# A change to a kernel

A Trainium2 kernel in raw Bass. Each change is traced through the code before it is run; then its result is given, and at the end why.

## The inputs

From the reference program:

~~~python
D_MODEL = 1024
BATCH = 1
SEQ = 512
DEPTH = 2
CHUNK = 64
Q_BLOCK = 128
PLE_DIM = 256
D_FF = 2816
CONV_DIM = 512
CONV_GROUPS = 8
CONV_K = 3
N_HEADS = 8
NOPE_DIM = 128
ROPE_DIM = 64
V_DIM = 128
Q_LORA = 384
KV_LORA = 256
ROPE_THETA = 10000.0
EPS = 1e-6
QK_DIM = NOPE_DIM + ROPE_DIM
ATTN_SCALE = QK_DIM ** -0.5
IN_SPLITS = (CONV_DIM, CONV_DIM, CONV_DIM, Q_LORA, KV_LORA, ROPE_DIM, D_MODEL, D_MODEL)
IN_COLS = sum(IN_SPLITS)
DEPTH_2 = 1
D_RNN = D_MODEL // 2
RNN_BLOCKS = 8
RNN_BLOCK = D_RNN // RNN_BLOCKS
CONV_WIDTH = 4
LRU_C = 8.0
HEAD_DIM = 64
N_KV = 2
REP = N_HEADS // N_KV
D_ATT = N_HEADS * HEAD_DIM
CMP_LEN = 32
CMP_STRIDE = 16
CMP_HIDDEN = 256
SLC_BLOCK = 64
SLC_TOPK = 16
WINDOW = 512
Q_BLOCK_2 = 64
D_FF_2 = 4 * D_MODEL
NEG = -1e30
FORCED = 1e4
_drawn_inputs = setup_inputs
def setup_inputs(seed=0):
    out = dict(first_inputs(seed))
    for name, value in second_inputs(seed + 1).items():
        if name != "x":
            out[name + "_2"] = value
    return out
def setup_inputs(seed=0):
    import zlib
    import numpy as np
    out = dict(_drawn_inputs(seed))
    spreads = {}
    factors = {'q_norm': 8.0,
     'kv_norm': 5.792,
     'ple_norm': 4.188,
     'lru_ba_2': 55.245,
     'lru_bx_2': 26.533,
     'cmp_pos_k_2': 8.0}
    for name, (base, spread) in spreads.items():
        noise = np.random.default_rng([zlib.crc32(name.encode()), seed]).standard_normal(out[name].shape)
        drawn = base * np.exp(spread * noise) if base else spread * noise
        out[name] = __import__('jax').numpy.asarray(drawn.astype(out[name].dtype))
    for name, factor in factors.items():
        out[name] = (out[name] * factor).astype(out[name].dtype)
    return out
~~~

## The kernel

This version passes the check below. Parts that the changes do not touch are left out, as marked.

~~~python
import numpy as np
import concourse.bass as bass
from concourse import mybir
from contextlib import ExitStack
F32 = mybir.dt.float32
F32R = mybir.dt.float32r
I32 = mybir.dt.int32
ALU = mybir.AluOpType
ACT = mybir.ActivationFunctionType
AX = mybir.AxisListType.X
P = 128
S = 512
D = 1024
KD = D // P
# ... lines 15 to 21 left out
EPS = 1e-6
# ... lines 23 to 50 left out
FF2_TILES = 4 * D // P
# ... lines 52 to 94 left out
def build(nc, I, out_t):
    ctx = ExitStack()
    with ctx:
        def sem(name):
            return ctx.enter_context(nc.semaphore(name))
# ... lines 100 to 102 left out
            return ctx.enter_context(nc.psum_tensor(name, shape, F32))
        base = [-(-nc.sbuf_base // 32) * 32]
        def place(name, cols, dt=F32, at=None):
            o = base[0] if at is None else at
            t = nc.alloc_sbuf_tensor_at(name, [P, cols], dt, offset=o)
            if at is None:
                base[0] += -(-cols * 4 // 32) * 32
            return t, o
        def tiles(t):
            return lambda i: t[:, i * S:(i + 1) * S]
        raw, _ = place("raw", RING * KD * P)
        w_hi, _ = place("w_hi", RING * KD * P, F32R)
        w_lo, _ = place("w_lo", RING * KD * P, F32R)
        h_t, _ = place("h", KD * S)
        u_hi_t, u_at = place("u_hi", KD * S, F32R)
        u_lo_t, _ = place("u_lo", KD * S, F32R)
        a_hi_t, a_at = place("a_hi", 9 * S, F32R)
        a_lo_t, _ = place("a_lo", 9 * S, F32R)
        gate_t, g_at = place("gate", 2 * KD * S)
        merged_t, _ = place("merged", 2 * KD * S, F32R, at=g_at)
        ux_t, _ = place("ux", 2 * KD * S, at=u_at)
        ax_t, _ = place("ax", 18 * S, at=a_at)
        work_t, _ = place("work", 16 * S)
        sq_t, _ = place("sq", S)
        acc_t, _ = place("acc", S)
        rs_t, _ = place("rs", S)
        cs_t, _ = place("rope_table", S)
        ones, _ = place("ones", P)
        ident, _ = place("ident", P)
        fold, _ = place("fold", P)
        ident_r, _ = place("ident_r", P, F32R)
        cmask_r, _ = place("chunk_mask_r", P, F32R)
        vec, _ = place("vec", N_VEC)
        stat_t, _ = place("row_stats", 72)
        mod_t, _ = place("mod", 48)
        col2, _ = place("col2", N_COL2)
        modc, _ = place("mod_cols", 32)
        h, u_hi, u_lo, a_hi, a_lo = map(tiles, (h_t, u_hi_t, u_lo_t, a_hi_t, a_lo_t))
        gate, ux, ax, work = map(tiles, (gate_t, ux_t, ax_t, work_t))
        sq, acc, rs, cs = sq_t[:, :], acc_t[:, :], rs_t[:, :], cs_t[:, :]
        vec0 = modc[:, 0:KD]
        small2 = stat_t[:, 32:64]
        eps_t = small2[:, 28:29]
        cmask = work(2)[:, 0:P]
        merged_hi = lambda m: merged_t[:, 2 * m * S:(2 * m + 1) * S]
        merged_lo = lambda m: merged_t[:, (2 * m + 1) * S:(2 * m + 2) * S]
        def wt(t, slot, n, k=None):
            o = slot.pos * KD * P
            return t[:, o:o + n * P] if k is None else t[:, o + k * P:o + (k + 1) * P]
        c_b = gate_t[:, ADA_BATCH * D:(ADA_BATCH + 1) * D]
        c_th = gate_t[:, (ADA_BATCH + 1) * D:(ADA_BATCH + 2) * D]
        proj = ps("proj", [P, RING, S])
        sc = ps("sc", [P, 2, S])
        tr = ps("tr", [P, S])
        ot = ps("ot", [P, S])
        raw_in = [sem(f"raw_in{p}") for p in range(RING)]
        w_hi_ready = sem("w_hi_ready")
        w_lo_ready = sem("w_lo_ready")
        slot_done = sem("slot_done")
        slot_read = sem("slot_read")
        b2_in, w1_in, w2_in = sem("b2_in"), sem("w1_in"), sem("w2_in")
        mods_ready, hf_ready, tmp_ready = sem("mods_ready"), sem("hf_ready"), sem("tmp_ready")
        xf_ready, rg_done, rg_tanh, la_ready = sem("xf_ready"), sem("rg_done"), sem("rg_tanh"), sem("la_ready")
        decay_ready, v2_ready, ix_ready, sqrt_ready = (sem(n) for n in ("decay_ready", "v2_ready", "ix_ready", "sqrt_ready"))
        gel_sq, gel_in, gel_tanh, rnn_ready = sem("gel_sq"), sem("gel_in"), sem("gel_tanh"), sem("rnn_ready")
        x_built, hid_in, hid_tanh, hid_ready = (sem(n) for n in ("x_built", "hid_in", "hid_tanh", "hid_ready"))
        hid_turned, hid_cols = sem("hid_turned"), sem("hid_cols")
        kv_cmp_done, kv_cmp_ready = sem("kv_cmp_done"), sem("kv_cmp_ready")
        g_tanh, g_turned, g_cols, g_ready = sem("g_tanh"), sem("g_turned"), sem("g_cols"), sem("g_ready")
        v2_turned, v2_copied, bias_step, bias_ready = (sem(n) for n in ("v2_turned", "v2_copied", "bias_step", "bias_ready"))
        dist_ready, hid_part = sem("dist_ready"), sem("hid_part")
        q_ready, cs_done, cs_exp, pc_step, pc_ready = (sem(n) for n in ("q_ready", "cs_done", "cs_exp", "pc_step", "pc_ready"))
# ... lines 175 to 181 stand in the diff
        relu_sq, h_out = sem("relu_sq"), sem("h_out")
        x_in = [sem(f"x_in{i}") for i in range(4)]
        vec0_in, const_in, col2_in, vec_in, p_in, ada_in = (
            sem(n) for n in ("vec0_in", "const_in", "col2_in", "vec_in", "p_in", "ada_in"))
        sqs_ready, comb_ready, sh_ready = sem("sqs_ready"), sem("comb_ready"), sem("sh_ready")
        consts_ready = sem("consts_ready")
        start_step = sem("start_step")
        pos_ready, sin_ready, c_tanh, lam_exp = (sem(n) for n in ("pos_ready", "sin_ready", "c_tanh", "lam_exp"))
        u_hi_ready, u_ready = sem("u_hi_ready"), sem("u_ready")
        sq_ready, sum_ready = sem("sq_ready"), sem("sum_ready")
        stat_done, rms_ready, rs_ready = sem("stat_done"), sem("rms_ready"), sem("rs_ready")
        tanh_ready, sil_ready, act_ready = sem("tanh_ready"), sem("sil_ready"), sem("act_ready")
        a_hi_ready, a_lo_ready = sem("a_hi_ready"), sem("a_lo_ready")
        ada_done = sem("ada_done")
        c_in, silu_ready, ada_sum = sem("c_in"), sem("silu_ready"), sem("ada_sum")
        lora_sq, lora_stat, lora_rms, lora_rs = (sem(n) for n in ("lora_sq", "lora_stat", "lora_rms", "lora_rs"))
        lora_norm, lora_hi, lora_ready = sem("lora_norm"), sem("lora_hi"), sem("lora_ready")
        kr_rope, kr_fold, kr_ready = sem("kr_rope"), sem("kr_fold"), sem("kr_ready")
        z_step, conv_y, conv_hi, conv_ready = sem("z_step"), sem("conv_y"), sem("conv_hi"), sem("conv_ready")
        gate_tanh = sem("gate_tanh")
        v_turned, v_ready = sem("v_turned"), sem("v_ready")
# ... lines 203 to 209 stand in the diff
        def norm_no(layer, e):
            return 4 * layer + e + 1
        ADDS = KD - 1
        LAYER_SUMS = 3 * KD + 2 * ADDS
        sums_x = lambda layer: ADDS + LAYER_SUMS * layer
        sums_done = lambda layer, e: sums_x(layer) + KD * (e + 1)
        sums_2 = lambda n: sums_x(DEPTH) + ADDS * (n - 9)
        sqs = lambda m: work(4 + m)
        sqs_gained = lambda m: ax(2 + m) if m < KD - 1 else ax(11)
        L2 = DEPTH
        xr, gr = (lambda j: ax(j)), (lambda j: ax(4 + j))
        KC, VC, KS, VS, KW, VW = (ax(8 + i) for i in range(6))
        q2 = lambda j: ax(14 + j)
        rms8 = ax(17)
        POST = 5
        gT = acc
        w1 = lambda kv, kt: gate_t[:, (kv * CMP_K + kt) * 2 * P:(kv * CMP_K + kt + 1) * 2 * P]
        pos2 = lambda kv: sq_t[:, 384 + 32 * kv:416 + 32 * kv]
        w2k = lambda m: sq_t[:, m * P:(m + 1) * P]
        w2v = lambda m: sq_t[:, 256 + 64 * m:320 + 64 * m]
        blocks = work_t[:, 14 * S:14 * S + CMP_K * 62]
        hid_x, hid_t = ax(8)[0:62, :], ax(9)[0:62, :]
        hid_c = acc[:, 0:248]
        hid = lambda kv, m: hid_c[:, (2 * kv + m) * 62:(2 * kv + m + 1) * 62]
        kcmp = cs_t[:, 0:N_CMP]
        vcmp = cs_t[0:N_CMP, 64:192]
        gcols = cs_t[:, 192:288]
        bias_c = ux_t[:, 8 * S:8 * S + HEADS * QT * N_CMP]
        vn_s, vn_w = ux(14), ux(15)
        pt_b = lambda par, k: work(8 + k) if par == 0 else gate(k)
        qbuf, p_c, pt_c = ux(10), ux_t[:, 12 * S:12 * S + QT * N_CMP], ux(13)
        @block.sync
        def _(sp):
            def load(slot, src):
                sp.wait_ge(w_lo_ready, slot.free)
                sp.dma_start(wt(raw, slot, slot.tiles), src).then_inc(raw_in[slot.pos], 16)
            sp.dma_start(work(0).bitcast(I32), I["positions"].partition_broadcast(P)).then_inc(const_in, 16)
            sp.dma_start(stat_t[:, 0:2], I["rope_consts"]).then_inc(const_in, 16)
            sp.dma_start(vec0, I["vec0"]).then_inc(vec0_in, 16)
            load(Slot(0, 0), I["first_slots"][0])
            for i in range(4):
                at = slice(2 * i * S, 2 * (i + 1) * S)
                sp.dma_start(h_t[:, at], I["x_t"][:, at]).then_inc(x_in[i], 16)
            def loads(layer, name, n, src, per=1):
                s0 = STAGE[name]
                if n > RING:
                    with sp.Fori(0, n // RING) as it:
                        for j in range(RING):
                            load(Slot(layer, s0 + j, it, RING), src(it * RING + j))
                else:
                    for j in range(n):
                        load(Slot(layer, s0 + j), src(j))
            def ffn(layer, f):
                name = f"ffn{f + 1}"
                for g, ft in enumerate(FF_GROUPS):
                    f0 = sum(FF_GROUPS[:g])
                    up_w = lambda i: I["ffn_gu"][f, layer, 2 * f0 + i]
                    first = (2 if g == 0 else 1) * RING if g < 2 else 0
                    for i in range(1 if f == 0 and g == 0 else 0, first):
                        load(Slot(layer, STAGE[f"{name}_up{g}"] + i), up_w(i))
                    if g < 2:
                        b = layer * 4 + f * 2 + g
                        if g == 0:
                            sp.wait_ge(slot_read, Slot(layer, STAGE[f"{name}_up0"]).done - 1)
                            sp.wait_ge(slot_done, Slot(layer, STAGE[f"{name}_up0"]).done - 1)
                            sp.dma_start(c_b, I["c_row"].partition_broadcast(P)).then_inc(c_in, 16)
                        sp.wait_ge(ada_done, b + 1)
                        sp.dma_start(gate_t[:, 0:ADA_BATCH * D], I["ada"][b]).then_inc(ada_in, 16)
                    with sp.Fori(0, 2 * ft // RING - first // RING) as it:
                        for j in range(RING):
                            load(Slot(layer, STAGE[f"{name}_up{g}"] + first + j, it, RING), up_w(first + it * RING + j))
                    if f == 0 and g == 0:
# ... lines 282 to 316 left out
            sp.wait_ge(stat_done, 10)
# ... lines 318 to 335 left out
        def _(pool):
# ... lines 337 to 340 left out
            pool.memset(eps_t[:, :], EPS).then_inc(consts_ready, 1)
# ... lines 342 to 405 left out
            for m in range(POST, KD):
                pool.tensor_tensor(gate(m), gate(m), rs, ALU.mult).then_inc(y_timed_pool, 1)
# ... lines 408 to 410 left out
        def _(act):
# ... lines 412 to 420 left out
            def rms(n, src=ot, width=D):
                act.wait_ge(stat_done, n + 1)
# ... lines 423 to 471 left out
            def core(layer, hd, slots):
# ... lines 473 to 488 left out
                act.activation(u_hi_t[:, bass.ds(hd * S, S)], ot[:, :], ACT.Copy).then_inc(o_hi_ready, 1)
            def copy_pt(n, qt):
                act.wait_ge(t_done, n * QT + QT - qt)
                dst = work_t[:, 11 * S:15 * S].rearrange("p (k s) -> p k s", s=S)[:, 0:qt + 1, qt * P:(qt + 1) * P]
                act.activation(dst, tr[:, 0:(qt + 1) * P].rearrange("p (k s) -> p k s", s=P), ACT.Copy)\
                   .then_inc(pt_ready, 1)
            with act.Fori(0, DEPTH) as layer:
# ... lines 496 to 504 left out
                for j in range(12):
                    split_hi(Slot(layer, s0 + j + AHEAD))
                    if j == 0:
                        act.wait_ge(lora_stat, 2 * layer + 1)
                        act.activation(work(11), ot[:, :], ACT.Sqrt, scale=1.0 / Q_LORA, bias=eps_t[:, 0:1])\
                           .then_inc(lora_rms, 1)
                        act.wait_ge(lora_stat, 2 * layer + 2)
                        act.activation(work(13), tr[:, :], ACT.Sqrt, scale=1.0 / KV_LORA, bias=eps_t[:, 0:1])\
# ... lines 513 to 522 left out
                        split_hi(Slot(layer, s0 + j + AHEAD, it, RING))
                        act.wait_ge(slot_read, Slot(layer, s0 + j, it, RING).done)
                        act.activation(gate_t[:, bass.ds((it * RING + j) * S, S)], work(13 + j % 2), ACT.Tanh,
                                       scale=0.5).then_inc(gate_tanh, 1)
                repeat(act, s0, 4, RING, gates)
                s0 = STAGE["heads"]
                for j in range(4):
                    split_hi(Slot(layer, s0 + j + AHEAD))
                exp(layer * HEADS, 3)
                exp(layer * HEADS, 2)
                def heads(it):
                    for q in range(2):
                        last = isinstance(it, int) and q == 1
                        slots = [Slot(layer, s0 + 4 * (q + 1) + j + AHEAD + (24 if isinstance(it, int) else 0),
                                      0 if isinstance(it, int) else it, 8) for j in range(4)]
                        core(layer, 2 * it + q, None if last else slots)
                with act.Fori(0, HEADS // 2 - 1) as it:
                    heads(it)
                heads(HEADS // 2 - 1)
                s0 = STAGE["branch_out"]
                for m in range(KD):
                    split_hi(Slot(layer, s0 + 2 * m + AHEAD))
                    split_hi(Slot(layer, s0 + 2 * m + 1 + AHEAD))
                    act.wait_ge(mg_ready, KD * layer + m + 1)
                    act.activation(merged_hi(m), work(4 + m % 2), ACT.Copy).then_inc(mg_hi, 1)
                s0 = STAGE["mix_out"]
                for m in range(KD):
                    split_hi(Slot(layer, s0 + m + AHEAD))
                    prep_hi(norm_no(layer, 1), m, vec[:, V_FFN2:], Slot(layer, s0 + m))
                ffn(layer, 1, 2)
                act.wait_ge(p_in, 16 * (layer + 1))
                act.wait_ge(slot_read, Slot(layer, STAGE["ple"]).done - 1)
                act.activation(a_hi_t[:, 0:2 * S], work_t[:, 12 * S:14 * S], ACT.Copy).then_inc(p_hi_ready, 1)
                s0 = STAGE["ple"]
                gain = lambda m: vec[:, V_NEXT + m:V_NEXT + m + 1]
                def square(m):
                    act.wait_ge(ple_step, KD * layer + m + 1)
                    act.activation(sqs(m), h(m), ACT.Square).then_inc(sqs_ready, 1)
                    act.activation(sqs_gained(m), h(m), ACT.Square, scale=gain(m)).then_inc(sqs_ready, 1)
                for m in range(KD):
                    end = m == KD - 1
                    if m == 0:
                        split_hi(Slot(layer, s0 + AHEAD))
                        split_hi(Slot(layer, s0 + AHEAD + 1))
                        rms(norm_no(layer, 2))
                        split_hi(Slot(layer, s0 + AHEAD + 2))
                    elif 1 < m < KD - 1:
                        split_hi(Slot(layer, s0 + 2 * m + AHEAD))
                    act.wait_ge(slot_read, Slot(layer, s0 + 2 * m).done)
                    act.activation(gate(m), work(m % 2), ACT.Tanh, scale=0.5).then_inc(ple_tanh, 1)
                    if m:
                        split_hi(Slot(layer, s0 + 2 * m + (0 if end else 1) + AHEAD))
                    if 0 < m < KD - 1:
                        square(m - 1)
                next_hi = lambda m: act.activation(u_hi(m), h(m), ACT.Copy, scale=gain(m)).then_inc(u_hi_ready, 1)
                next_hi(0)
                square(KD - 2)
                next_hi(1)
                square(KD - 1)
                split_hi(Slot(layer, LAYER_SLOTS + 1))
                for m in range(2, KD):
                    next_hi(m)
            def ahead(s):
                if s + AHEAD < B2_SLOTS:
                    split_hi(Slot(L2, s + AHEAD))
            def shifted(n, sh):
                for m in range(KD + 1):
                    if m < KD:
                        act.activation(work(2 + m), acc, ACT.Copy, scale=mod_t[:, sh + m:sh + m + 1]).then_inc(sh_ready, 1)
                    if m:
                        act.wait_ge(tmp_ready, KD * (n == 11) + m)
                        act.activation(u_hi(m - 1), work(1 + m), ACT.Copy).then_inc(u_hi_ready, 1)
            act.wait_ge(comb_ready, 2)
            act.activation(acc, rs, ACT.Sqrt, scale=1.0 / D).then_inc(rms_ready, 1)
            act.wait_ge(rms_ready, 9)
            shifted(9, 0)
            act.activation(rms8, ot[:, :], ACT.Sqrt, scale=1.0 / D, bias=eps_t[:, 0:1]).then_inc(rms_ready, 1)
            for s in range(IN2):
                ahead(s)
                if s == 2:
                    act.wait_ge(pos_ready, 2)
                    act.activation(small2[:, 8:12], small2[:, 8:12], ACT.Exp, scale=-1.0).then_inc(lam_exp, 1)
                if 5 <= s <= 8:
                    j = s - 5
                    act.wait_ge(mods_ready, 1)
                    act.wait_ge(rg_done, j + 1)
                    act.activation(work(6 + j), sc[:, 0, :], ACT.Tanh, scale=0.5, bias=small2[:, 20 + j:21 + j]).then_inc(rg_tanh, 1)
                    act.activation(work(10 + j), sc[:, 1, :], ACT.Tanh, scale=0.5, bias=small2[:, 24 + j:25 + j]).then_inc(rg_tanh, 1)
                if 7 <= s <= 10:
                    j = s - 7
                    act.wait_ge(la_ready, j + 1)
                    if j >= 2:
                        act.wait_ge(v2_ready, j - 1)
                    act.activation(work(14 + j % 2), work(6 + j), ACT.Exp, scale=2.0).then_inc(decay_ready, 1)
                    act.activation(xr(j), work(6 + j), ACT.Exp).then_inc(decay_ready, 1)
                    act.wait_ge(decay_ready, 3 * j + 2)
                    act.activation(work(6 + j), work(6 + j), ACT.Tanh, scale=-1.0).then_inc(decay_ready, 1)
                if s == 12:
                    for j in range(4):
                        act.wait_ge(v2_ready, j + 1)
                        act.activation(work(6 + j), work(6 + j), ACT.Sqrt).then_inc(sqrt_ready, 1)
                if s == 15:
                    act.wait_ge(slot_read, Slot(L2, 14).done)
                    act.activation(gT, gT, ACT.Tanh, scale=0.5).then_inc(g_tanh, 1)
                if 13 <= s <= 16:
                    j = s - 13
                    act.wait_ge(ix_ready, 4)
                    act.activation(work(2 + j), gr(j), ACT.Square).then_inc(gel_sq, 1)
                if 14 <= s <= 17:
                    j = s - 14
                    act.wait_ge(gel_in, j + 1)
                    act.activation(work(2 + j), work(2 + j), ACT.Tanh, scale=0.7978845608028654).then_inc(gel_tanh, 1)
                if s == 17:
                    act.wait_ge(hid_in, 1)
                    act.activation(hid_t, hid_t, ACT.Tanh, scale=0.7978845608028654).then_inc(hid_tanh, 1)
            act.wait_ge(dist_ready, 2)
            act.wait_ge(slot_done, Slot(L2, IN2 - 1).done)
            for n in range(HEADS):
                head = 4 * (n % 2) + n // 2
                bc = bias_c[:, head * QT * N_CMP:(head + 1) * QT * N_CMP]
                act.activation(bc, work(0)[:, 0:QT * N_CMP], ACT.Copy, scale=-SLOPES[head]).then_inc(bias_ready, 1)
                act.activation(u_hi(head), work(1), ACT.Copy, scale=-SLOPES[head]).then_inc(bias_ready, 1)
            def copy_pt2(n, par, qt):
                for br, bank in enumerate((tr[:, :], proj[:, 3, :])):
                    act.wait_ge(t2_done, 2 * (n * QT + QT - 1 - qt) + br + 1)
                    to = pt_b(par, 0) if br else work(4)
                    dst = bass.AP(to.tensor, to.offset + qt * P, [to.ap[0], (S, qt + 1), (1, P)])
                    act.activation(dst, bank[:, 0:(qt + 1) * P].rearrange("p (k s) -> p k s", s=P), ACT.Copy).then_inc(pt2_ready, 1)
            def exp_2(n, qt):
                w, q = (qt + 1) * P, qt % 2
                act.wait_ge(nmax2, n * QT + QT - qt)
                for br, bank in enumerate((sc, proj)):
                    act.activation(work(2 * br + q)[:, 0:w], bank[:, q, 0:w], ACT.Exp,
                                   bias=stat_t[:, 8 + 2 * q + br:9 + 2 * q + br],
                                   accum_out=stat_t[:, 12 + 2 * q + br:13 + 2 * q + br]).then_inc(exp2, 1)
            def enter2(n):
                exp_2(n, 3)
                act.wait_ge(cs_sub, n + 1)
                act.activation(p_c, p_c, ACT.Exp).then_inc(cs_exp, 1)
                exp_2(n, 2)
            def core2(j, par, last):
                n = 2 * j + par
                copy_pt2(n, par, 3)
                exp_2(n, 1)
                copy_pt2(n, par, 2)
                exp_2(n, 0)
                act.wait_ge(tc_done, n + 2)
                act.activation(pt_c[0:N_CMP, :], proj[0:N_CMP, 2, :], ACT.Copy).then_inc(ptc_ready, 1)
                copy_pt2(n, par, 1)
                copy_pt2(n, par, 0)
# ... lines 673 to 681 left out
            for k in range(KD):
# ... lines 683 to 687 left out
                act.activation(work(k), gr(k) if k < 4 else work(8 + k), ACT.Square).then_inc(mix_sq, 1)
            for i in range(2):
                act.wait_ge(mix_stat, i + 1)
                act.activation(work(8 + i), sc[:, i, :], ACT.Sqrt, scale=1.0 / 512, bias=eps_t[:, 0:1]).then_inc(mix_rms, 1)
            for k in range(KD):
                act.wait_ge(mix_norm, k + 1)
# ... lines 694 to 699 left out
            act.wait_ge(comb_ready, 3)
            act.activation(sq, rs, ACT.Sqrt, scale=1.0 / D).then_inc(rms_ready, 1)
# ... lines 702 to 704 left out
            act.wait_ge(comb_ready, 5)
            act.activation(acc, rs, ACT.Sqrt, scale=1.0 / D).then_inc(rms_ready, 1)
# ... lines 707 to 728 left out
        def _(pe):
# ... lines 730 to 745 left out
            def stat(n, done):
                pe.wait_ge(sum_ready, done)
                pe.matmul(ot[:, :], ones[:, :], acc, start=True, stop=True).then_inc(stat_done, 1)
# ... lines 749 to 778 left out
            def turn(n, qt):
# ... lines 780 to 784 left out
                for k in range(qt + 1):
                    mm = pe.transpose(tr[:, k * P:(k + 1) * P], work(9 + qt % 2)[:, k * P:(k + 1) * P], ident[:, :])
                mm.then_inc(t_done, 1)
            def enter(layer, hd, q):
# ... lines 789 to 795 left out
                for t in range(QT):
                    mm = pe.transpose(tr[:, t * P:(t + 1) * P], work(6)[:, t * P:(t + 1) * P], ident[:, :])
                mm.then_inc(v_turned, 1)
            def core(layer, hd, q, slots):
# ... lines 800 to 817 left out
                for k in range(QT):
                    mm = pe.matmul(ot[:, k * P:S], work(7 + q)[:, k * P:(k + 1) * P], work(11 + k)[:, k * P:S],
                                   start=k == 0, stop=True, skip_group_check=True)
                mm.then_inc(o_done, 1)
            with pe.Fori(0, DEPTH) as layer:
# ... lines 823 to 828 left out
                for j in range(5):
                    pe.wait_ge(lora_sq, 5 * layer + j + 1)
                    bank = ot if j < 3 else tr
# ... lines 832 to 864 left out
                slot_mm(Slot(layer, s0), lambda k: (merged_hi(k), merged_lo(k)),
                        lambda k: pe.wait_ge(merged_ready, KD * layer + k + 1))
# ... lines 867 to 878 left out
            pe.matmul(tr[:, :], ones[:, :], sq, start=True, stop=True).then_inc(stat_done, 1)
            for s in range(IN2):
# ... lines 881 to 890 left out
                if s in (14, 16):
# ... lines 892 to 894 left out
                    for kt in range(CMP_K):
                        mm = pe.matmul(ot[0:62, kv * 2 * P:(kv + 1) * 2 * P], blocks[:, kt * 62:(kt + 1) * 62], w1(kv, kt),
                                       start=kt == 0, stop=kt == CMP_K - 1)
                    mm.then_inc(hid_part, 1)
                if s == 16:
                    pe.wait_ge(g_tanh, 1)
                    for t in range(QT):
                        mm = pe.transpose(tr[:, t * P:(t + 1) * P], gT[:, t * P:(t + 1) * P], ident[:, :])
# ... lines 903 to 910 left out
            for i in range(4):
                mm = pe.transpose(tr[:, i * 62:(i + 1) * 62], hid_x[:, i * P:(i + 1) * P], ident[0:62, 0:62])
# ... lines 913 to 932 left out
            def turn2(n, qt):
                i = n * QT + QT - 1 - qt
                for br, bank in enumerate((tr[:, :], proj[:, 3, :])):
# ... lines 936 to 948 left out
            def values(par, pt, vn):
                for k in range(QT):
                    mm = pe.matmul(ot[half(par), k * P:S], vn[:, k * P + 64 * par:k * P + 64 * par + 64], pt(k)[:, k * P:S],
# ... lines 952 to 956 left out
            def core2(j, par, first, last):
# ... lines 958 to 978 left out
                pe.matmul(ot[half(par), :], vcmp[:, half(par)], pt_c[0:N_CMP, :], start=True, stop=True)
# ... lines 980 to 992 left out
            for k in range(KD):
                pe.wait_ge(mix_sq, k + 1)
                mm = pe.matmul(sc[:, k // 4, :], ones[:, :], work(k), start=k % 4 == 0, stop=k % 4 == 3)
                if k % 4 == 3:
                    mm.then_inc(mix_stat, 1)
# ... lines 998 to 1000 left out
            for m in range(KD):
                pe.wait_ge(sqs_ready, 6 * KD + m + 1)
                mm = pe.matmul(ot[:, :], ones[:, :], ax(8 + m), start=m == 0, stop=m == KD - 1)
            mm.then_inc(stat_done, 1)
# ... lines 1005 to 1014 left out
        def _(dve):
# ... lines 1016 to 1028 left out
            def inv_rms(n):
                dve.wait_ge(rms_ready, n + 1)
                dve.reciprocal(rs, acc).then_inc(rs_ready, 1)
            def normed(slot, dst, n):
                dve.wait_ge(rs_ready, n + 1)
                dve.wait_ge(slot_done, slot.done)
                return dve.tensor_tensor(dst, proj[:, slot.pos, :], rs, ALU.mult)
# ... lines 1036 to 1062 left out
            def ffn(layer, f, e):
# ... lines 1064 to 1066 left out
                for g, ft in enumerate(FF_GROUPS):
# ... lines 1068 to 1101 left out
                    if g < 2:
                        for m in range(KD):
# ... lines 1104 to 1108 left out
                            if m < ADA_BATCH:
                                w = gate_t[:, m * D:(m + 1) * D]
# ... lines 1111 to 1148 left out
            def enter(n, q):
# ... lines 1150 to 1152 left out
                dve.tensor_copy(work(7 + q), tr[:, :]).then_inc(v_ready, 1)
                row_norm(n, 3)
                row_norm(n, 2)
            def core(layer, hd, q, slots, ahead):
# ... lines 1157 to 1173 left out
                dve.tensor_tensor(u_lo_t[:, at], ot[:, :], u_hi_t[:, at].bitcast(F32), ALU.subtract).then_inc(o_ready, 1)
            with dve.Fori(0, DEPTH) as layer:
# ... lines 1176 to 1239 left out
                        normed(Slot(layer, s0 + j, it, RING), work(13 + j % 2), norm_no(layer, 0)).then_inc(slot_read, 1)
                repeat(dve, s0, 4, RING, gates)
                s0 = STAGE["heads"]
                for j in range(4):
                    split_lo(Slot(layer, s0 + j + AHEAD))
                    head_evac(Slot(layer, s0 + j), j, 0)
                enter(layer * HEADS, 0)
                def heads(it):
                    end = isinstance(it, int)
                    for q in range(2):
                        o = s0 + 4 * (q + 1) + (24 if end else 0)
                        r = 0 if end else it
                        slots = [Slot(layer, o + j, r, 8) for j in range(4)]
                        ahead = [Slot(layer, o + j + AHEAD, r, 8) for j in range(4)]
                        core(layer, 2 * it + q, q, None if end and q else slots, ahead)
                with dve.Fori(0, HEADS // 2 - 1) as it:
                    heads(it)
                heads(HEADS // 2 - 1)
                s0 = STAGE["branch_out"]
                for m in range(KD):
                    q = m % 2
                    for br in range(2):
                        slot = Slot(layer, s0 + 2 * m + br)
                        split_lo(Slot(layer, s0 + 2 * m + br + AHEAD))
                        dve.wait_ge(gate_tanh, 16 * (layer + 1) + 2)
                        dve.wait_ge(slot_done, slot.done)
                        dve.scalar_tensor_tensor(work(2 * q + br), gate(2 * m + br), 1.0, proj[:, slot.pos, :], ALU.add,
                                                 ALU.mult).then_inc(slot_read, 1)
                    dve.wait_ge(slot_read, slot.done)
                    dve.tensor_tensor(work(4 + q), work(2 * q), work(2 * q + 1), ALU.add).then_inc(mg_ready, 1)
                    dve.wait_ge(mg_hi, KD * layer + m + 1)
                    dve.tensor_tensor(merged_lo(m), work(4 + q), merged_hi(m).bitcast(F32), ALU.subtract)\
                       .then_inc(merged_ready, 1)
                s0 = STAGE["mix_out"]
                for m in range(KD):
                    slot = Slot(layer, s0 + m)
                    split_lo(Slot(layer, s0 + m + AHEAD))
                    dve.wait_ge(slot_done, slot.done)
                    dve.scalar_tensor_tensor(h(m), proj[:, slot.pos, :], 0.5, h(m), ALU.mult, ALU.add).then_inc(slot_read, 1)
                    if m:
                        prep_lo(norm_no(layer, 1), m - 1, vec[:, V_FFN2:])
                prep_lo(norm_no(layer, 1), KD - 1, vec[:, V_FFN2:])
                ffn(layer, 1, 2)
                s0 = STAGE["ple"]
                for m in range(KD):
                    end = m == KD - 1
                    if m == 0:
                        split_lo(Slot(layer, s0 + AHEAD))
                        split_lo(Slot(layer, s0 + AHEAD + 1))
                    elif 1 < m < KD - 1:
                        split_lo(Slot(layer, s0 + 2 * m + AHEAD))
                    if m == 0:
                        dve.wait_ge(p_hi_ready, layer + 1)
                        dve.tensor_tensor(a_lo_t[:, 0:2 * S], work_t[:, 12 * S:14 * S], a_hi_t[:, 0:2 * S].bitcast(F32),
                                          ALU.subtract).then_inc(p_split, 1)
                        inv_rms(norm_no(layer, 2))
                        split_lo(Slot(layer, s0 + AHEAD + 2))
                    normed(Slot(layer, s0 + 2 * m), work(m % 2), norm_no(layer, 2)).then_inc(slot_read, 1)
                    slot = Slot(layer, s0 + 2 * m + 1)
                    if m and not end:
                        split_lo(Slot(layer, s0 + 2 * m + 1 + AHEAD))
                    dve.wait_ge(ple_tanh, KD * layer + m + 1)
                    dve.wait_ge(slot_done, slot.done)
                    dve.scalar_tensor_tensor(work(2 + m % 2), gate(m), 1.0, proj[:, slot.pos, :], ALU.add, ALU.mult)\
                       .then_inc(slot_read, slot.inc)
                    dve.wait_ge(slot_read, slot.done)
                    dve.scalar_tensor_tensor(h(m), work(2 + m % 2), 0.5, h(m), ALU.mult, ALU.add).then_inc(ple_step, 1)
                for m in range(KD):
                    if m in (0, 2):
                        split_lo(Slot(layer, LAYER_SLOTS + m // 2))
                    prep_lo(norm_no(layer, 3), m, vec[:, V_NEXT:])
            def ahead(s):
# ... lines 1312 to 1317 stand in the diff
            for i, (gain, part) in enumerate(((C_PRE, 1), (C_POST, 2), (C_PREM, 4), (C_POSTM, 5))):
                link(dve.scalar_tensor_tensor(modc[:, 8 * i:8 * i + 8], mod_t[:, 8 * part:8 * part + 8], 1.0, c2(gain, 8),
                                              ALU.add, ALU.mult))
            link(dve.tensor_tensor(modc[:, 0:KD], modc[:, 0:KD], vec[:, V_NEXT:V_NEXT + KD], ALU.mult))
            dve.tensor_scalar(small2[:, 20:28], c2(C_BA, 8), 0.5, None, ALU.mult).then_inc(mods_ready, 1)
            def modulated(n, gain):
                for m in range(KD + 1):
                    if m < KD:
                        dve.wait_ge(sh_ready, KD * (n == 11) + m + 1)
                        dve.scalar_tensor_tensor(work(2 + m), h(m), modc[:, gain + m:gain + m + 1], work(2 + m), ALU.mult,
                                                 ALU.add).then_inc(tmp_ready, 1)
# ... lines 1329 to 1339 stand in the diff
                xv = blocks.rearrange("p (t c) -> p t c", c=62)
                for half in range(2):
                    gp, hp = slice(64 * g, 64 * g + 64), slice(64 * half, 64 * half + 64)
                    rows = (KC, VC)[kv][gp, half:half + 1]
                    tok = bass.AP(rows.tensor, rows.offset, [rows.ap[0], (2, CMP_K), (16, N_CMP)])
                    pos = pos2(kv)[gp, half:32:2].unsqueeze(2).to_broadcast([64, CMP_K, N_CMP])
                    dve.tensor_tensor(xv[hp, :, g * N_CMP:(g + 1) * N_CMP], tok, pos, ALU.add).then_inc(x_built, 1)
            for s in range(IN2):
                ahead(s)
                slot = Slot(L2, s)
                if s == 17:
                    dve.wait_ge(hid_part, 2)
                    link(dve.tensor_copy(hid_x, ot[0:62, :]))
                    link(dve.tensor_tensor(hid_t, hid_x, hid_x, ALU.mult))
                    link(dve.tensor_scalar(hid_t, hid_t, 0.044715, 1.0, ALU.mult, ALU.add))
                    dve.tensor_tensor(hid_t, hid_t, hid_x, ALU.mult).then_inc(hid_in, 1)
                if s == 0:
                    dve.wait_ge(rms_ready, 9)
                    dve.reciprocal(rs, acc).then_inc(rs_ready, 1)
                    dve.wait_ge(rs_ready, 9)
                if s == 1:
                    dve.wait_ge(rms_ready, 10)
                    dve.reciprocal(rms8, rms8).then_inc(rs_ready, 1)
                if 2 <= s <= 9:
                    m = s - 2
                    dve.wait_ge(rs_ready, 10)
                    dve.wait_ge(tmp_ready, KD)
                    dve.scalar_tensor_tensor(h(m), h(m), vec[:, V_NEXT + m:V_NEXT + m + 1], rms8, ALU.mult, ALU.mult)\
                       .then_inc(hf_ready, 1)
                if s == 1:
                    lam = col2[:, C_LAM:C_LAM + 4]
                    top, z, zz = (small2[:, 4 * i:4 * i + 4] for i in range(1, 4))
                    link(dve.tensor_scalar(top, lam, -1.0, None, ALU.mult))
                    link(dve.tensor_tensor(z, lam, top, ALU.max))
                    dve.tensor_scalar(top, top, 0.0, None, ALU.max).then_inc(pos_ready, 1)
                if s == 3:
                    dve.wait_ge(lam_exp, 1)
                    link(dve.tensor_scalar(zz, z, 2.0, None, ALU.add))
                    link(dve.reciprocal(zz, zz))
                    link(dve.tensor_tensor(z, z, zz, ALU.mult))
                    link(dve.tensor_tensor(zz, z, z, ALU.mult))
                    poly = small2[:, 16:20]
                    link(dve.tensor_scalar(poly, zz, 1.0 / 15, 1.0 / 13, ALU.mult, ALU.add))
                    for d in (11, 9, 7, 5, 3, 1):
                        link(dve.tensor_tensor(poly, poly, zz, ALU.mult))
                        link(dve.tensor_scalar(poly, poly, 1.0 / d, None, ALU.add))
                    link(dve.tensor_tensor(poly, poly, z, ALU.mult))
                    link(dve.scalar_tensor_tensor(top, poly, 2.0, top, ALU.mult, ALU.add))
                    link(dve.tensor_scalar(small2[:, 0:4], top, -4.0, None, ALU.mult))
                if 15 <= s:
                    dve.wait_ge(slot_done, slot.done)
                    dve.scalar_tensor_tensor(dst[s], proj[:, slot.pos, :], 0.125, rs, ALU.mult, ALU.mult).then_inc(slot_read, 1)
                else:
                    evac(slot, dst[s], rs)
                if 4 <= s <= 7:
                    j = s - 4
                    dve.wait_ge(slot_read, Slot(L2, j).done)
                    xf = work(2 + j)
                    w = lambda tap: c2(C_CW + 4 * tap + j)
                    link(dve.tensor_scalar(xf, xr(j), w(3), c2(C_CB + j), ALU.mult, ALU.add))
                    for back in (1, 2, 3):
                        i = dve.scalar_tensor_tensor(xf[:, back:S], xr(j)[:, 0:S - back], w(3 - back), xf[:, back:S], ALU.mult, ALU.add)
                        if back < 3:
                            link(i)
                    i.then_inc(xf_ready, 1)
                if 6 <= s <= 9:
                    j = s - 6
                    dve.wait_ge(rg_tanh, 2 * j + 2)
                    dve.tensor_scalar(work(6 + j), work(6 + j), 1.0, small2[:, j:j + 1], ALU.add, ALU.mult).then_inc(la_ready, 1)
                if 8 <= s <= 11:
                    j = s - 8
                    dve.wait_ge(decay_ready, 3 * j + 3)
# ... lines 1412 to 1436 left out
                if s == 17:
# ... lines 1438 to 1441 left out
                    dve.tensor_scalar(gcols.rearrange("p (t c) -> p t c", t=QT),
                                      tr[:, :].rearrange("p (t c) -> p t c", t=QT)[:, :, 0:24],
                                      1.0, 0.5, ALU.add, ALU.mult).then_inc(g_cols, 1)
            dve.wait_ge(hid_turned, 1)
            dve.tensor_copy(hid_c, tr[:, 0:248]).then_inc(hid_cols, 1)
# ... lines 1447 to 1506 left out
            def take2(j, par):
                rows = slice(64 * par, 64 * par + 64)
                dve.wait_ge(o2_done, 2 * j + par + 1)
                dve.tensor_copy(work_t[rows, bass.ds((12 + j) * S, S)], ot[rows, :]).then_inc(o2_ready, 1)
# ... lines 1511 to 1535 left out
            dve.wait_ge(mix_rms, 2)
            for k in range(KD + 1):
                src = lambda k: gr(k) if k < 4 else work(8 + k)
                if k < KD:
                    dve.scalar_tensor_tensor(src(k), src(k), c2(C_RNN + k), work(9 - k // 4), ALU.mult, ALU.mult).then_inc(mix_norm, 1)
# ... lines 1541 to 1544 left out
            link(dve.scalar_tensor_tensor(rs, sq, EPS * D, sq, ALU.mult, ALU.mult))
# ... lines 1546 to 1548 left out
            dve.wait_ge(stat_done, 11)
            dve.tensor_tensor(rs, rs, ot[:, :], ALU.add).then_inc(comb_ready, 1)
# ... lines 1551 to 1559 left out
            dve.tensor_scalar(rs, rs, EPS, None, ALU.mult).then_inc(comb_ready, 1)
            dve.wait_ge(stat_done, 12)
            dve.wait_ge(comb_ready, 4)
            dve.tensor_tensor(rs, rs, ot[:, :], ALU.add).then_inc(comb_ready, 1)
            modulated(11, 16)
            dve.wait_ge(rms_ready, 12)
            dve.reciprocal(rs, acc).then_inc(rs_ready, 1)
            def ff(g):
                end = isinstance(g, int)
                for i in range(2 * KD):
# ... lines 1570 to 1573 left out
                    if i < KD:
                        dve.wait_ge(rs_ready, 11)
                        dve.scalar_tensor_tensor(work(i % 4), proj[:, slot.pos, :], 0.0, rs, ALU.max, ALU.mult).then_inc(slot_read, 1)
# ... lines 1577 to 1597 left out
            dve.reciprocal(rs, acc).then_inc(rs_ready, 1)
# ... lines 1599 to 1601 left out
            for m in range(POST + 1):
                if m < POST:
                    dve.tensor_tensor(gate(m), gate(m), rs, ALU.mult).then_inc(y_timed, 1)
# ... lines 1605 to 1616 left out
def lay_out(i):
# ... lines 1618 to 1625 left out
    o["vec"] = stack(lambda l: np.concatenate(
        [columns(v) for v in (i["mix_norm"][l], i["ffn2_norm"][l], i["ple_norm"][l], nxt[l], i["q_norm"][l], i["kv_norm"][l])]
        + [columns(i["conv_w"][l, t]) for t in range(3)], axis=1))
    gu = []
    for f in ("ffn1", "ffn2"):
# ... lines 1631 to 1635 left out
        o[f + "_dn8"] = stack(lambda l: np.concatenate([slots_of(w[l, :D]), slots_of(w[l, D:2 * D])]))
        o[f + "_dn6"] = stack(lambda l: slots_of(w[l, 2 * D:]))
    o["ffn_gu"] = np.stack(gu)
    def w_in(l):
# ... lines 1640 to 1647 left out
        gc, gm = slots_of(w[:, at:at + D]), slots_of(w[:, at + D:])
# ... lines 1649 to 1667 left out
    o["ada"] = c(i["ada_w_2"][0].T.reshape(8, ADA_BATCH, P, D).transpose(0, 2, 1, 3)).reshape(8, P, ADA_BATCH * D)
# ... lines 1669 to 1677 left out
    gates = np.concatenate([gates, np.zeros((D, P - gates.shape[1]), w.dtype)], axis=1)
# ... lines 1679 to 1695 left out
    o["ff2"] = c(np.concatenate([slots_of(i["w_ff2_2"][0][g * D:(g + 1) * D]) for g in range(FF2_GROUPS)]))
    return o
def kernel(**inputs):
# ... lines 1699 to 1707 left out
    return np.ascontiguousarray(got.transpose(1, 0, 2).reshape(D, S).T)[None]
~~~

## The check

Each version is built for the chip and then run in the instruction-level simulator with its race detector on. The run must end, and the outputs must be finite and agree with the reference within bounds. A version can fail by a data race, a semaphore race, a deadlock, NaN or inf, wrong values, a read of memory that it has not written, or a refusal by the build. The simulator fills memory that was never written with NaN and refuses most reads of bytes that still belong to an earlier tile. The race detector takes semaphore waits and drains, with what follows from them, as order. Queue order serves between TensorE's matmuls and transposes, except in the row-tile case below; on another engine it does not order a compute instruction's write after an earlier compute instruction's read, whatever the distance. It also counts as data races, when nothing orders them, two engines on one PSUM bank and 32-partition quadrant, reads included; two matmuls from different row tiles of one tiling mode into one bank and quadrant; and two Pool instructions in which different Q7 cores both read or both write the same 16 partitions, the cores being counted from each operand's start partition. A wait on an engine's compute instruction covers its earlier compute instructions. Most reads of SBUF or PSUM bytes last written under another tensor's name are refused, padding included.

## Change 1, to the kernel above

~~~diff
--- before.py
+++ after.py
@@ -175,7 +175,7 @@
         cs_sub, tc_done, ptc_ready = sem("cs_sub"), sem("tc_done"), sem("ptc_ready")
         s2_done, max2, nmax2, exp2, inv2 = sem("s2_done"), sem("max2"), sem("nmax2"), sem("exp2"), sem("inv2")
         ginv2, p2_ready, t2_done, pt2_ready, o2_done, o2_ready = (sem(n) for n in ("ginv2", "p2_ready", "t2_done", "pt2_ready", "o2_done", "o2_ready"))
-        mix_sq, mix_stat, mix_rms, mix_rs, mix_norm = (sem(n) for n in ("mix_sq", "mix_stat", "mix_rms", "mix_rs", "mix_norm"))
+        mix_sq, mix_stat, mix_rms, mix_norm = (sem(n) for n in ("mix_sq", "mix_stat", "mix_rms", "mix_norm"))
         h_scaled, y_timed, h_out_pool = sem("h_scaled"), sem("y_timed"), sem("h_out_pool")
         y_timed_pool = sem("y_timed_pool")
         y_scaled, h2_ready, y_zero = sem("y_scaled"), sem("h2_ready"), sem("y_zero")
@@ -203,7 +203,7 @@
         s_done, mx_ready, nmax_ready, exp_ready = sem("s_done"), sem("mx_ready"), sem("nmax_ready"), sem("exp_ready")
         rinv_ready, p_ready, t_done, pt_ready = sem("rinv_ready"), sem("p_ready"), sem("t_done"), sem("pt_ready")
         o_done, o_hi_ready, o_ready = sem("o_done"), sem("o_hi_ready"), sem("o_ready")
-        mg_step, mg_ready, mg_hi, merged_ready = sem("mg_step"), sem("mg_ready"), sem("mg_hi"), sem("merged_ready")
+        mg_ready, mg_hi, merged_ready = sem("mg_ready"), sem("mg_hi"), sem("merged_ready")
         p_hi_ready, p_split, ple_tanh, ple_step = sem("p_hi_ready"), sem("p_split"), sem("ple_tanh"), sem("ple_step")
         out_done = sem("out_done")
         block = ctx.enter_context(nc.Block())
@@ -1312,6 +1312,11 @@
                 if s + AHEAD < B2_SLOTS:
                     split_lo(Slot(L2, s + AHEAD))
             c2 = lambda at, n=1: col2[:, at:at + n]
+            dve.wait_ge(stat_done, 9)
+            dve.tensor_scalar(rs, ot[:, :], EPS, EPS * EPS * D, ALU.mult, ALU.add).then_inc(comb_ready, 1)
+            dve.wait_ge(stat_done, 10)
+            dve.wait_ge(comb_ready, 1)
+            dve.tensor_tensor(rs, rs, tr[:, :], ALU.add).then_inc(comb_ready, 1)
             dve.wait_ge(ada_done, 9)
             dve.wait_ge(col2_in, 16)
             link(dve.tensor_tensor(mod_t[:, :], mod_t[:, :], c2(C_ADAB, 48), ALU.add))
@@ -1329,11 +1334,6 @@
                     if m:
                         dve.wait_ge(u_hi_ready, n * KD + m)
                         dve.tensor_tensor(u_lo(m - 1), work(1 + m), u_hi(m - 1).bitcast(F32), ALU.subtract).then_inc(u_ready, 1)
-            dve.wait_ge(stat_done, 9)
-            dve.tensor_scalar(rs, ot[:, :], EPS, EPS * EPS * D, ALU.mult, ALU.add).then_inc(comb_ready, 1)
-            dve.wait_ge(stat_done, 10)
-            dve.wait_ge(comb_ready, 1)
-            dve.tensor_tensor(rs, rs, tr[:, :], ALU.add).then_inc(comb_ready, 1)
             modulated(9, 0)
             dst = [xr(j) for j in range(4)] + [gr(j) for j in range(4)] + [KC, VC, KS, VS, KW, VW, gT] + [q2(j) for j in range(4)]
             def build_blocks(kv, g):
~~~

### Trace

1. The diff, hunk by hunk.
 - Hunk 1 drops the semaphore `mix_rs`; `mix_sq`, `mix_stat`, `mix_rms` and `mix_norm` stay.
 - Hunk 2 drops `mg_step`; `mg_ready`, `mg_hi` and `merged_ready` stay.
 - Hunk 3 adds, on Vector, ahead of `dve.wait_ge(ada_done, 9)`, the pair that builds `rs` from `ot` and `tr`. It has waits on `stat_done` 9 and 10 and `comb_ready` 1, and increments `comb_ready` to 1 and 2.
 - Hunk 4 removes the same five lines from just before `modulated(9, 0)`. The net effect is a move of the pair above all work on `mod_t`, `modc` and `small2[:, 20:28]`.

2. Are the dropped names still used? No printed line uses `mix_rs`: the mix part waits on `mix_rms`, then uses `work(9 - k // 4)`. `mg_step` is also absent from the branch_out code, which uses `slot_read`, `mg_ready`, `mg_hi` and `merged_ready`. Some lines are left out, so a use there cannot be seen. On the printed lines this closes.

3. Is the early write of `rs` safe after earlier Vector reads of it? The last printed normalising read is `normed(Slot(layer, s0 + 2 * m), ...)` at m = 7, with `.then_inc(slot_read, 1)`. The following `dve.wait_ge(slot_read, slot.done)` for slot s0+15 covers it. That wait precedes `ple_step`, so it precedes the moved write. Closed by that wait.

4. Can the moved waits deadlock? `stat_done` 9 and 10 come from TensorE sums of the final h squares. Scalar makes these in `square(m)` after `ple_step`, with `scale=gain(m)` taken from `vec`, not from `mod_t` or `modc`. Vector has finished `prep_lo` for all eight m before the moved lines. No printed producer of those sums needs `mods_ready`. The second operation waits on `comb_ready` 1, given by the first. The total is still 2, so `act.wait_ge(comb_ready, 2)` can be met.

5. PSUM: Vector reads `ot` after `stat_done` 9 and `tr` after `stat_done` 10. Scalar reads `ot` for `rms8` only after `comb_ready` 2, so the two engines do not meet in that bank. The later TensorE transpose into `tr` at s = 16 waits on `g_tanh`, far downstream. Closed by `act.wait_ge(comb_ready, 2)` and `pe.wait_ge(g_tanh, 1)`. The operands are the same as before the move: each operation has one PSUM input and an SBUF output, which is legal.

6. What did `comb_ready` 2 imply before the move? Vector order was: `link(dve.tensor_tensor(mod_t[:, :], mod_t[:, :], c2(C_ADAB, 48), ALU.add))`, the four `modc` operations, the product with `vec`, `mods_ready`, then the pair. A wait on a Vector compute instruction covers its earlier ones, so `comb_ready` 2 published the finished `mod_t`. After the move, `comb_ready` 2 precedes the add into `mod_t`. Does any consumer depend on the old meaning?

7. Scalar, all lines printed:
 - `act.wait_ge(comb_ready, 2)`
 - `act.activation(acc, rs, ACT.Sqrt, scale=1.0 / D)`, raising `rms_ready` to 9
 - `act.wait_ge(rms_ready, 9)`, Scalar's own increment
 - `shifted(9, 0)`: m = 0 issues `act.activation(work(2), acc, ACT.Copy, scale=mod_t[:, 0:1])` with no further wait.
 The first later Vector-derived wait is `tmp_ready` >= 1, met in the m = 1 trip after the reads of `mod_t[:, 0:1]` and `mod_t[:, 1:2]` are both issued. `act.wait_ge(mods_ready, 1)` stands first at s = 5, well after.

8. Vector on the other side: after `comb_ready` 2 it passes `ada_done` 9 and `col2_in` 16, then reads and writes all 48 columns of `mod_t`, columns 0 and 1 included. Could another chain order this write before Scalar's read at m = 0? Scalar's condition is `comb_ready` 2 plus its own Sqrt; neither follows from the add. Nor does the add wait on `sh_ready`. The pair of accesses is unordered in both directions. The architecture page of the Trainium skill has engines as independent processors ordered only by semaphores.

9. The middle trip m = 4 reads `mod_t[:, 4:5]` after `tmp_ready` 3 from the m = 3 trip. `modulated` issues its first `tmp_ready` after the linked `mod_t` add, so reads from m = 2 on are ordered. At m = 7 likewise. The fault is confined to columns 0 and 1. If Scalar ran first, it would use the shift without the `C_ADAB` bias, so values could also be wrong.

10. Other consumers: `modulated(9, 0)` reads `modc` on Vector after the mod work, in its old position. Scalar's gate Tanh with `small2[:, 20 + j:21 + j]` has its own `mods_ready` wait. Those close.

11. Weighing: the semaphore counts and the `rs`, `ot` and `tr` accesses hold. The missing order between Vector's write of `mod_t` and Scalar's scale read at m = 0 and 1 is present on every schedule and is reported before any value comparison. The forecast is a data race on `mod_t` in SBUF.

Verdict before the run: it fails with a data race (chance of passing: 3 in 100).

### Result

The version failed with a data race.

~~~text
RaceCondition: Single-core race (core 0)
READ(mod_73) without proper synchronization with prior op WRITE(mod_73) which is DVE instruction #1815, but this READ is only synchronized with DVE instructions through #1814.
Prior Instruction I-14189 : DVE TensorTensor wait:S[col2_in]>=16 out=[dt.float32@mod_73_set:[[48, 128], [1, 48]]] in=[dt.float32@mod_73_set:[[48, 128], [1, 48]], dt.float32@col2_74_set+72:[[120, 128], [1, 48]]] op=AluOpType.add  update:S[start_step]++1
Current Instruction I-4563 : ACT Activation wait:S[rms_ready]>=9 out=[dt.float32@work_61_set+1024:[[8192, 128], [1, 512]]] in=[dt.float32@acc_63_set:[[512, 128], [1, 512]], 0, dt.float32@mod_73_set:[[48, 128], [1, 1]], 0] func=ActivationFunctionType.Copy  update:S[sh_ready]++1
~~~

## Trying a fix

Steps 7 to 9 found this. `READ(mod_73)` is Scalar's first `shifted(9, 0)` copy, `wait:S[rms_ready]>=9`. Vector's #1815 is the `C_ADAB` add; `comb_ready` 2 covers only #1814. The repair needs Scalar to wait for `mods_ready` 1 before `shifted`, which also covers column 1 and keeps the move.

~~~diff
--- before.py
+++ after.py
@@ -596,4 +596,5 @@
             act.activation(acc, rs, ACT.Sqrt, scale=1.0 / D).then_inc(rms_ready, 1)
             act.wait_ge(rms_ready, 9)
+            act.wait_ge(mods_ready, 1)
             shifted(9, 0)
             act.activation(rms8, ot[:, :], ACT.Sqrt, scale=1.0 / D, bias=eps_t[:, 0:1]).then_inc(rms_ready, 1)
~~~

The increment of `mods_ready` follows the linked add on Vector, so the wait orders every shift copy after the write of `mod_t`. Its printed Vector path waits on `ada_done` and `col2_in`, not on `sh_ready` or `rms_ready` 9, so no cycle shows. The Sqrt into `acc` stays ahead of the new wait; a left-out reader of `acc` or user of `comb_ready` could still have leaned on the old order. The failing run reached the copy without reporting that, so the risk is small. Chance of passing: 93 in 100.

The patched version passed the check.

The pass confirms that `mods_ready` 1 before `shifted(9, 0)` orders both exposed columns in the simulator; the patched version was not run on a chip. The patch cures the fault. It keeps the moved pair and the early Sqrt, but the first shift copies can no longer overlap the `modc` and `small2` work, which is more than the add they need. The forecast's doubt about left-out readers drew no report.

## Why change 1 failed

The deciding rule comes from the check's text: a wait on an engine's compute instruction covers its earlier compute instructions; it does not cover those that follow. Before the change, the add into `mod_t` stood ahead of the pair, so Scalar's wait for `comb_ready` 2 protected the scale reads without naming them.

The hazard is real on a chip: the Trainium skill's architecture page says that engines run in parallel and are ordered only through semaphores. After the move nothing makes Scalar wait for the add, so it can read the shift before the bias is added. Whether timing usually hides it was not run.

The trace in hindsight. The forecast was right. Steps 6 to 8 decided it: they state what `comb_ready` 2 used to cover, and step 7 adds that `mods_ready` is awaited first at s = 5. Step 9 rightly extends the fault to column 1, though the message shows column 0 alone. Step 2 rested on left-out lines for the dropped names, and so did step 4 for part of the chain behind `stat_done` 9 and 10. The pass of the patched version, which keeps both removals and the moved pair, settles these doubts for the simulator. The unbiased shift values suggested in step 9 were not seen in a run.

To carry over. When a block that raises a semaphore is moved ahead of other work on its engine, list what that work reads and writes. Then check each access on another engine that relied on the semaphore: a read or a write of what the work writes, a write of what the work reads, and in PSUM any access, reads included, to a bank and 32-partition quadrant that the work uses, must still be ordered after the work.
